# A change to a kernel

A Trainium2 kernel in Tile. Each change is traced through the code before it is run; then its result is given, and at the end why.

## The inputs

From the reference program:

~~~python
D_MODEL = 1024
BATCH = 1
SEQ = 1024
DEPTH = 2
DEC_BATCH = 1
DEC_SEQ = 64
PAST_LEN = 512
CHUNK = 64
Q_BLOCK = 128
N_EVEN = (DEPTH + 1) // 2
N_ODD = DEPTH // 2
EPS = 1e-6
SB_HEADS = 8
SB_DIM = 64
SB_WIDTH = SB_HEADS * SB_DIM
HG_HEADS = 4
HG_DK = 128
HG_DV = 128
HG_KW = HG_HEADS * HG_DK
HG_VW = HG_HEADS * HG_DV
EVEN_SPLITS = (SB_WIDTH, 2 * SB_WIDTH, 3 * SB_WIDTH, 3 * SB_WIDTH + HG_KW,
               3 * SB_WIDTH + 2 * HG_KW, 3 * SB_WIDTH + 2 * HG_KW + HG_VW)
EVEN_IN = 3 * SB_WIDTH + 2 * HG_KW + 2 * HG_VW
EVEN_OUT = SB_WIDTH + HG_VW
LRU_WIDTH = D_MODEL
LRU_BLOCKS = 8
LRU_BLK = LRU_WIDTH // LRU_BLOCKS
CONV_W = 4
C_SCALE = 8.0
D_FF = -(-8 * D_MODEL // (3 * 256)) * 256
N_MOD = 6
kernel_name = "hybrid_stickbreak_hgrn2_rglru_stream_step"
f32 = jnp.float32
~~~

The reference program's inputs, by name, type and shape:

~~~text
x_prompt: float32 [1, 1024, 1024]
x_sample: float32 [1, 64, 1024]
cache_sb_k: float32 [1, 1, 512, 8, 64]
cache_sb_v: float32 [1, 1, 512, 8, 64]
state_hgrn: float32 [1, 1, 4, 128, 128]
state_conv: float32 [1, 1, 3, 1024]
state_lru: float32 [1, 1, 1024]
c_prompt: float32 [1, 1024]
c_sample: float32 [1, 1024]
norm_mix: float32 [2, 1024]
norm_ffn: float32 [2, 1024]
w_ada: float32 [2, 1024, 6144]
b_ada: float32 [2, 6144]
w_in_even: float32 [1, 1024, 3584]
w_out_even: float32 [1, 1024, 1024]
hg_gnorm: float32 [1, 512]
hg_lb_logits: float32 [3, 512]
w_in_odd: float32 [1, 1024, 2048]
conv_w: float32 [1, 4, 1024]
conv_b: float32 [1, 1024]
lru_wa: float32 [1, 8, 128, 128]
lru_ba: float32 [1, 1024]
lru_wx: float32 [1, 8, 128, 128]
lru_bx: float32 [1, 1024]
lru_lambda: float32 [1, 1024]
w_out_odd: float32 [1, 1024, 1024]
ffn_wg: float32 [2, 1024, 2816]
ffn_wu: float32 [2, 1024, 2816]
ffn_wd: float32 [2, 2816, 1024]
final_norm: float32 [1024]
~~~

## The kernel

This version passes the check below. Parts that the changes do not touch are left out, as marked.

~~~python
from contextlib import ExitStack
import numpy as np
import concourse.bass as bass
import concourse.tile as tile
from concourse import mybir
from concourse._compat import with_exitstack
F32 = mybir.dt.float32
F32R = mybir.dt.float32r
U8 = mybir.dt.uint8
AF = mybir.ActivationFunctionType
ALU = mybir.AluOpType
P = 128
NP_ = 1024
NS = 64
NT = NP_ + NS
KD = 8
FF = 22
EPS = 1e-6
CH = [(0, 384), (384, 384), (768, 320)]
RNG = [[(0, 384, 0)], [(384, 384, 0)], [(768, 256, 0), (1024, 64, 1)]]
LEVELS = (1, 2, 4, 8, 16, 32)
SOON = 4000
LATE = 4000
# ... lines 24 to 26 left out
def hybrid_encoder(ctx: ExitStack, tc: tile.TileContext, I, O):
    nc = tc.nc
    V, S, G, PE = nc.vector, nc.scalar, nc.gpsimd, nc.tensor
    dma = nc.sync.dma_start
    const = ctx.enter_context(tc.tile_pool(name="const", bufs=1))
    unit = ctx.enter_context(tc.tile_pool(name="unit", bufs=8))
    wp = ctx.enter_context(tc.tile_pool(name="wp", bufs=2))
    psum = ctx.enter_context(tc.tile_pool(name="psum", bufs=2, space=bass.MemoryType.PSUM))
    dram = ctx.enter_context(tc.tile_pool(name="dram", bufs=1, space=bass.MemoryType.DRAM))
    def phase_pool(name):
        return tc.tile_pool(name=name, bufs=1, reuse_waits="tile")
    def soon():
        return tc.high_priority(offset=SOON)
    def later():
        return tc.high_priority(offset=-LATE)
    def bank(tag):
        return psum.tile([P, 512], F32, name="ps_" + tag, tag=tag, bufs={"mm": 2, "z": 2, "t": 2, "o": 2}[tag])
    def u(tag, dt=F32, name=None):
        return unit.tile([P, NT], dt, name=name or "u" + tag, tag="u" + tag)
    def split(src, hi, lo, lo_eng=None):
        S.copy(hi, src)
        (lo_eng or G).tensor_sub(lo, src, hi.bitcast(F32))
    def raw_tile():
        return wp.tile([P, 1024], F32, name="w_raw", tag="w_raw")
    def load_w(src, pool=None, tag="w"):
        pool = pool or wp
        raw = raw_tile()
        dma(raw, src)
        hi = pool.tile([P, 1024], F32R, name="w_hi", tag=tag + "_hi", bufs=2)
        lo = pool.tile([P, 1024], F32R, name="w_lo", tag=tag + "_lo", bufs=2)
        with soon():
            split(raw, hi, lo)
        return hi, lo
    def passes(w, h, k):
        hi, lo = w
        return ((hi, h[0][k]), (hi, h[1][k]), (lo, h[0][k]))
    tick = []
    def gemm_chunk(w, h, consume, ci, ks):
        c0, n = CH[ci]
        ps = bank("mm")
# ... lines 67 to 74 left out
        if tick:
            tick[0]()
    def gemm(w, h, consume, ks=range(KD)):
        for ci in range(3):
            gemm_chunk(w, h, consume, ci, ks)
    def gemm_group(blocks, h):
        for ci in range(3):
            for w, consume in blocks:
                gemm_chunk(w, h, consume, ci, range(KD))
    vec = const.tile([P, V_END], F32, name="vec")
    c_sb = const.tile([P, KD, 2], F32, name="c_sb")
    ident = const.tile([P, P], F32, name="ident")
    masks = const.tile([P, 6, P], U8, name="masks")
    causal = const.tile([P, P], F32, name="causal")
    strict = const.tile([P, P], F32, name="strict")
    ones = const.tile([P, P], F32, name="ones")
    eps = const.tile([P, 1], F32, name="eps")
    sc = const.tile([P, KD, 2], F32, name="sc")
    mods = [const.tile([P, 48, 2], F32, name=f"mods{l}") for l in range(2)]
    scale = [[const.tile([P, KD, 2], F32, name=f"scale{l}{i}") for i in range(2)] for l in range(2)]
# ... lines 95 to 100 left out
    def load_consts():
        dma(ident, I["ident"])
        dma(causal, I["causal"])
        dma(strict, I["strict"])
        mraw = raw_tile()
        dma(mraw[:, :768], I["masks"])
        V.tensor_copy(masks.rearrange("p a b -> p (a b)"), mraw[:, :768])
    def mod(l, i):
        return mods[l][:, i * KD:(i + 1) * KD, :]
    def finish_mods(l, i, j0=0, j1=KD):
        m = mods[l][:, i * KD + j0:i * KD + j1, :]
        b = vec[:, V_BADA + l * 48 + i * KD + j0:V_BADA + l * 48 + i * KD + j1]
        V.tensor_add(m, m, b.unsqueeze(2).to_broadcast([P, j1 - j0, 2]))
        if i in (2, 5):
            V.tensor_scalar_add(m, m, 1.0)
        if i in (1, 4):
            w = i // 3
            g = vec[:, V_NORM + (2 * l + w) * KD + j0:V_NORM + (2 * l + w) * KD + j1]
            V.scalar_tensor_tensor(scale[l][w][:, j0:j1, :], m, 1.0, g.unsqueeze(2).to_broadcast([P, j1 - j0, 2]),
                                   ALU.add, ALU.mult)
    def mods_pe(t):
        raw = raw_tile()
        dma(raw, I["ada0"][t])
        ps = bank("o")
        for k in range(KD):
            PE.matmul(ps[:, :2], raw[:, k * P:(k + 1) * P], sc[:, k, :], start=(k == 0), stop=(k == KD - 1))
        V.tensor_copy(mods[0][:, t, :], ps[:, :2])
    def load_cbc(pool, tag, v0, k0, nk):
        t = pool.tile([P, 2, nk], F32, name="cbc", tag=tag)
        dma(t, I["cT2"][:, k0:k0 + nk].partition_broadcast(P))
        for v in range(2):
            sg = raw_tile()
            S.activation(sg[:, :nk], t[:, v, :], AF.Sigmoid)
            V.tensor_mul(t[:, v, :], t[:, v, :], sg[:, :nk])
        return t
    def mods_dve(dst, row, cb, junk, k0, nk):
        raw = raw_tile()
        dma(raw[:, :nk], I["adaT"][row][:, k0:k0 + nk])
        for v in range(2):
            V.scalar_tensor_tensor(junk(), raw[:, :nk], 1.0, cb[:, v, :], ALU.mult, ALU.mult,
                                   accum_out=dst[:, v:v + 1])
    def slots(pool, tag, bufs, n, per, width=384):
        box = []
        def get():
            i = len(box) % (n * per)
            if len(box) < n * per and i % per == 0:
                get.tiles.append(pool.tile([P, per, width], F32, name="ntmp", tag=tag, bufs=bufs))
            box.append(0)
            return get.tiles[i // per][:, i % per, :]
        get.tiles = []
        return get
    def norm_stats(ci, x, tmp, keep=None):
        c0, n = CH[ci]
        accs = [tmp()[:, :n], tmp()[:, :n]]
        for k in range(KD):
            xs = x[k][:, c0:c0 + n]
            e = 1 if k in (1, 4, 7) else 0
            if k < 2:
                S.activation(accs[e], xs, AF.Square)
            else:
                sq = tmp()[:, :n]
                S.activation(sq, xs, AF.Square)
                (G if e else V).tensor_add(accs[e], accs[e], sq)
        ps = bank("o")
        for e in range(2):
            PE.matmul(ps[:, :n], ones, accs[e], start=(e == 0), stop=(e == 1))
        rs = (keep or tmp)()[:, :n]
        S.activation(rs, ps[:, :n], AF.Sqrt, bias=eps, scale=1.0 / 1024)
        V.reciprocal(rs, rs)
        return rs
    def norm_apply(ci, k, x, rs, l, w, h, tmp):
        c0, n = CH[ci]
        v = tmp()[:, :n]
        V.tensor_mul(v, x[k][:, c0:c0 + n], rs)
        for r0, rn, b in RNG[ci]:
            o = r0 - c0
            V.tensor_scalar(v[:, o:o + rn], v[:, o:o + rn], scale[l][w][:, k, b:b + 1],
                            mods[l][:, (3 * w) * KD + k, b:b + 1], ALU.mult, ALU.add)
        split(v, h[0][k][:, c0:c0 + n], h[1][k][:, c0:c0 + n])
    def new_h(hi_tag, lo_tag):
        return [u(hi_tag, F32R, "h_hi") for _ in range(KD)], [u(lo_tag, F32R, "h_lo") for _ in range(KD)]
    def norm_into(l, w, hi_tag, lo_tag, x, tmp):
        box = []
        def after(ci):
            if not box:
                box.append(new_h(hi_tag, lo_tag))
            rs = norm_stats(ci, x, tmp)
            for k in range(KD):
                norm_apply(ci, k, x, rs, l, w, box[0], tmp)
        return box, after
    def project(ws, hs, x, gate, after=None):
        nk = len(ws)
        for ci, (c0, n) in enumerate(CH):
            for m in range(KD):
                ps = bank("z" if m % 2 else "t")
                i = 0
                for (whi, wlo), (hhi, hlo) in zip(ws, hs):
                    for a, b in ((whi, hhi), (whi, hlo), (wlo, hhi)):
                        PE.matmul(ps[:, :n], a[:, m * P:(m + 1) * P], b[:, c0:c0 + n],
                                  start=(i == 0), stop=(i == 3 * nk - 1))
                        i += 1
                with soon():
                    for r0, rn, b in RNG[ci]:
                        V.scalar_tensor_tensor(x[m][:, r0:r0 + rn], ps[:, r0 - c0:r0 - c0 + rn], gate[:, m, b:b + 1],
                                               x[m][:, r0:r0 + rn], ALU.mult, ALU.add)
            if after is not None:
                after(ci)
    def ffn(l, x, h, fp, after):
        pend = []
        def down(fs, aft=None):
            ws = [load_w(I["wd"][l, f], fp, "wd") for f, _ in fs]
            project(ws, [hh for _, hh in fs], x, mod(l, 5), aft)
        def gate_up(f, wx=None):
            sg = {}
            hid = [None, None]
            def gate_c(ci, c0, n, ps):
                sg[ci] = fp.tile([P, 384], F32, name="sg", bufs=6 if f < 2 else 6)
                S.activation(sg[ci][:, :n], ps, AF.Silu)
            def up_c(ci, c0, n, ps):
                if hid[0] is None:
                    hid[:] = [fp.tile([P, NT], F32R, name="hid_hi", bufs=3), fp.tile([P, NT], F32R, name="hid_lo", bufs=3)]
                t = sg[ci][:, :n]
                V.tensor_mul(t, t, ps)
                split(t, hid[0][:, c0:c0 + n], hid[1][:, c0:c0 + n], V)
            pool, tag = (fp, "wd") if wx else (None, "w")
            wg = load_w(I["wg"][l, f], pool, tag)
            wu = load_w(I["wu"][l, f], pool, tag)
            return [(wg, gate_c), (wu, up_c)], (f, hid)
        b0, p0 = gate_up(0)
        b1, p1 = gate_up(1, True)
        gemm_group(b0 + b1, h)
        pend += [p0, p1]
        for f in range(2, FF):
            blocks, p = gate_up(f)
            for w, consume in blocks:
                gemm(w, h, consume)
            pend.append(p)
            if len(pend) == 3:
                down(pend[:2])
                pend = pend[2:]
        down(pend, after)
    o_dram = dram.tile([KD, P, NT], F32, name="o_dram")
    wi = I["w_in_even"]
    with phase_pool("mix") as mp:
        def sm(shape, name, dt=F32):
            return mp.tile(shape, dt, name=name, tag="sm", bufs=3)
        ntmp = lambda: sm([P, 384], "ntmp")
        btmp = slots(mp, "W", 4, 3, 5)
        x = [u("A", name="x") for _ in range(KD)]
        for c0, n in CH:
            for k in range(KD):
                dma(x[k][:, c0:c0 + n], I["xT"][:, k, c0:c0 + n])
        rs = [norm_stats(ci, x, btmp, ntmp) for ci in range(3)]
        h = new_h("B", "C")
        first = [wi[4], wi[8]]
        ws = []
        banks = {}
        for k in range(KD):
            mods_pe(k)
            mods_pe(KD + k)
            finish_mods(0, 0, k, k + 1)
            finish_mods(0, 1, k, k + 1)
            for ci in range(3):
                norm_apply(ci, k, x, rs[ci], 0, 0, h, btmp)
            if k == 0:
                ws = [load_w(s_) for s_ in first]
                for bi in range(2):
                    for ci in range(3):
                        banks[bi, ci] = bank(("mm", "mm", "t", "z", "z", "t")[3 * bi + ci])
            for bi in range(2):
                for ci, (c0, n) in enumerate(CH):
                    for i, (a, b) in enumerate(passes(ws[bi], h, k)):
                        PE.matmul(banks[bi, ci][:, :n], a[:, k * P:(k + 1) * P], b[:, c0:c0 + n],
                                  start=(k == 0 and i == 0), stop=(k == KD - 1 and i == 2))
        load_consts()
        def copy_to(dst):
            def c(ci, c0, n, ps):
                S.copy(dst[:, c0:c0 + n], ps)
            return c
        def attn_in(pr):
            kf, vf, qf = (u("A", name=nm) for nm in ("kf", "vf", "qf"))
            if pr == 0:
                for bi, t in enumerate((kf, vf)):
                    for ci, (c0, n) in enumerate(CH):
                        copy_to(t)(ci, c0, n, banks[bi, ci][:, :n])
            else:
                gemm(load_w(wi[4 + pr]), h, copy_to(kf))
                gemm(load_w(wi[8 + pr]), h, copy_to(vf))
            gemm(load_w(wi[pr]), h, copy_to(qf))
            dma(O["kT"][:, pr, :], kf)
            dma(O["vT"][:, pr, :], vf)
            return kf, vf, qf
        def attn_prep(pr, hh, kf, vf, qf):
            r = 64 * hh
            ck = sm([P, 512], "ck")
            dma(ck[r:r + 64], I["ckT"][r:r + 64, pr, :])
            cv = sm([P, 4, 64], "cv")
            dma(cv, I["cv"][:, :, pr * P + r:pr * P + r + 64])
            ks = mp.tile([P, 1600], F32R, name="ks", tag="kv", bufs=3)
            for d0, src in ((0, kf[:, :1024]), (1024, ck), (1536, kf[:, 1024:])):
                d1 = d0 + src.shape[1]
                S.copy(ks[r:r + 64, d0:d1], src[r:r + 64])
                G.tensor_sub(ks[64 - r:128 - r, d0:d1], src[r:r + 64], ks[r:r + 64, d0:d1].bitcast(F32))
            vs = mp.tile([P, 13, 2, 64], F32R, name="vs", tag="kv", bufs=3)
            S.copy(vs[:, 8:12, 0, :], cv)
            G.tensor_sub(vs[:, 8:12, 1, :], cv, vs[:, 8:12, 0, :].bitcast(F32))
            for tg in range(3):
                ps = bank("t").rearrange("p (a b) -> p a b", a=4)
                nt = 4 if tg < 2 else 1
                rows = P if tg < 2 else 64
                for a in range(nt):
                    c0 = (tg * 4 + a) * P
                    PE.transpose(ps[:rows, a, :], vf[:, c0:c0 + rows], ident)
                d0 = tg * 4 if tg < 2 else 12
                src = ps[:rows, 0:nt, r:r + 64]
                S.copy(vs[:rows, d0:d0 + nt, 0, :], src)
                V.tensor_sub(vs[:rows, d0:d0 + nt, 1, :], src, vs[:rows, d0:d0 + nt, 0, :].bitcast(F32))
            return ks, vs
        def attn_w(r, g, qf, ks):
            q0 = 256 * g
            nq = 256 if g < 4 else 64
            M = P if g < 4 else 64
            qs = mp.tile([P, 2, 256], F32R, name="qs", tag="qs", bufs=3)
            for rr in (r, 64 - r):
                S.copy(qs[rr:rr + 64, 0, :nq], qf[r:r + 64, q0:q0 + nq])
            for rr in (r, 64 - r):
                G.tensor_sub(qs[rr:rr + 64, 1, :nq], qf[r:r + 64, q0:q0 + nq], qs[r:r + 64, 0, :nq].bitcast(F32))
            subs = []
            for s in range(2 if g < 4 else 1):
                nk = (2 * g + s + 1) * P if g < 4 else 576
                k0 = 0 if g < 4 else 1024
                W = mp.tile([P, 2, 1024], F32, name="W", tag="W", bufs=4)
                for b0 in range(0, nk, 512):
                    bn = min(512, nk - b0)
                    z = bank("z")
                    for j in range(2):
                        PE.matmul(z[:M, :bn], qs[:, j, s * P:s * P + M], ks[:, k0 + b0:k0 + b0 + bn],
                                  start=(j == 0), stop=(j == 1))
                    S.activation(W[:M, 0, b0:b0 + bn], z[:M, :bn], AF.Sigmoid, scale=-0.125)
                    S.activation(W[:M, 1, b0:b0 + bn], z[:M, :bn], AF.Sigmoid, scale=0.125)
                om, be = W[:M, 0, :], W[:M, 1, :]
                d = nk - M
                V.tensor_tensor_scan(om[:, d:nk][:, ::-1], om[:, d:nk][:, ::-1], causal[:M, :M][:, ::-1],
                                     1.0, ALU.mult, ALU.max)
                G.tensor_mul(be[:, d:nk], be[:, d:nk], strict[:M, :M])
                if d:
                    V.tensor_tensor_scan(om[:, 0:d][:, ::-1], om[:, 0:d][:, ::-1], om[:, 0:d][:, ::-1],
                                         om[:, d:d + 1], ALU.mult, ALU.bypass)
                V.tensor_mul(be[:, 0:nk - 1], be[:, 0:nk - 1], om[:, 1:nk])
                subs.append(be)
            return subs
        def attn_o(pr, r, g, subs, vs):
            q0 = 256 * g
            nq = 256 if g < 4 else 64
            po = bank("o")
            if g < 4:
                tiles = [(kt, 256 if kt <= 2 * g else 128) for kt in range(2 * g + 2)]
                for t0 in range(0, len(tiles), 2):
                    pt = bank("t")
                    off = 0
                    for kt, _ in tiles[t0:t0 + 2]:
                        for s in range(2):
                            if kt <= 2 * g + s:
                                PE.transpose(pt[:, off:off + P], subs[s][:, kt * P:(kt + 1) * P], ident)
                                off += P
                    wt = mp.tile([P, 2, 512], F32R, name="wt", tag="wt", bufs=2)
                    S.copy(wt[:, 0, :off], pt[:, :off])
                    V.tensor_sub(wt[:, 1, :off], pt[:, :off], wt[:, 0, :off].bitcast(F32))
                    off = 0
                    for kt, w_ in tiles[t0:t0 + 2]:
                        for j in range(2):
                            PE.matmul(po[:, 256 - w_:256], vs[:, kt].rearrange("p a b -> p (a b)"),
                                      wt[:, j, off:off + w_], start=(kt == 0 and j == 0),
                                      stop=(kt == 2 * g + 1 and j == 1), skip_group_check=True)
                        off += w_
            else:
                pt = bank("t")
                for kt in range(5):
                    kn = P if kt < 4 else 64
                    PE.transpose(pt[:kn, kt * 64:kt * 64 + 64], subs[0][:, kt * P:kt * P + kn], ident[:64, :64])
                wt = mp.tile([P, 2, 512], F32R, name="wt", tag="wt", bufs=2)
                for rows, a, b in ((P, 0, 256), (64, 256, 320)):
                    S.copy(wt[:rows, 0, a:b], pt[:rows, a:b])
                    V.tensor_sub(wt[:rows, 1, a:b], pt[:rows, a:b], wt[:rows, 0, a:b].bitcast(F32))
                for kt in range(5):
                    kn = P if kt < 4 else 64
                    for j in range(2):
                        PE.matmul(po[:, :64], vs[:kn, 8 + kt].rearrange("p a b -> p (a b)"),
                                  wt[:kn, j, kt * 64:kt * 64 + 64], start=(kt == 0 and j == 0),
                                  stop=(kt == 4 and j == 1))
            ot = sm([64, 2, 256], "ot")
            with soon():
                S.copy(ot[:, 0, :nq], po[64:128, :nq])
                V.tensor_add(ot[:, 1, :nq], po[0:64, :nq], ot[:, 0, :nq])
            dma(o_dram[pr, r:r + 64, q0:q0 + nq], ot[:, 1, :nq])
        lb = const.tile([P, 4], F32, name="lb")
        olb = const.tile([P, 4], F32, name="olb")
        def hgrn_consts():
            lg = vec[:, V_LB:V_LB + 12].rearrange("p (r h) -> p r h", r=3)
            mx = sm([P, 4], "mx")
            e3 = sm([P, 3, 4], "e3")
            V.tensor_max(mx, lg[:, 0, :], lg[:, 1, :])
            V.tensor_max(mx, mx, lg[:, 2, :])
            V.tensor_sub(e3, lg, mx.unsqueeze(1).to_broadcast([P, 3, 4]))
            S.activation(e3, e3, AF.Exp)
            V.tensor_add(mx, e3[:, 0, :], e3[:, 1, :])
            V.tensor_add(mx, mx, e3[:, 2, :])
            V.reciprocal(mx, mx)
            V.tensor_mul(lb, e3[:, 0, :], mx)
            V.tensor_scalar(olb, lb, -1.0, 1.0, ALU.mult, ALU.add)
        def hgrn_in(hd):
            def un(name):
                if hd % 2 == 0 or name == "hvT":
                    return u("A", name=name)
                return mp.tile([P, NT], F32, name=name, tag="W", bufs=4)
            Q, K, F, gt, vf = (un(nm) for nm in ("hQ", "hK", "hF", "hg", "hvT"))
            def q_c(ci, c0, n, ps):
                t = ntmp()[:, :n]
                S.activation(t, ps, AF.Sigmoid)
                V.scalar_tensor_tensor(Q[:, c0:c0 + n], ps, 128.0 ** -0.5, t, ALU.mult, ALU.mult)
            def f_c(ci, c0, n, ps):
                S.activation(F[:, c0:c0 + n], ps, AF.Sigmoid)
                V.tensor_scalar(F[:, c0:c0 + n], F[:, c0:c0 + n], olb[:, hd:hd + 1], lb[:, hd:hd + 1],
                                ALU.mult, ALU.add)
                V.tensor_scalar(K[:, c0:c0 + n], F[:, c0:c0 + n], -1.0, 1.0, ALU.mult, ALU.add)
            def g_c(ci, c0, n, ps):
                S.activation(gt[:, c0:c0 + n], ps, AF.Sigmoid)
                V.tensor_mul(gt[:, c0:c0 + n], gt[:, c0:c0 + n], ps)
            gemm(load_w(wi[16 + hd]), h, f_c)
            gemm(load_w(wi[12 + hd]), h, q_c)
            gemm(load_w(wi[20 + hd]), h, copy_to(vf))
            gemm(load_w(wi[24 + hd]), h, g_c)
            return Q, K, F, gt, vf
        def hgrn(hd, Q, K, F, gt, vf):
            vt = mp.tile([P, 9, P], F32, name="vt", tag="kv", bufs=3)
            A = mp.tile([P, 9, P], F32, name="A", tag="kv", bufs=3)
            def tok_major(dst, src):
                for tg in range(3):
                    ps = bank("t").rearrange("p (a b) -> p a b", a=4)
                    nt = 4 if tg < 2 else 1
                    rows = P if tg < 2 else 64
                    for a in range(nt):
                        c0 = (tg * 4 + a) * P
                        PE.transpose(ps[:rows, a, :], src[:, c0:c0 + rows], ident)
                    S.copy(dst[:rows, tg * 4:tg * 4 + nt, :], ps[:rows, :nt, :])
            tok_major(vt, vf)
            def level(mask):
                out = []
                for tg in range(3):
                    ps = bank("z" if tg % 2 == 0 else "t").rearrange("p (a b) -> p a b", a=4)
                    nt = 4 if tg < 2 else 1
                    L = P if tg < 2 else 64
                    for a in range(nt):
                        c0 = (tg * 4 + a) * P
                        PE.matmul(ps[:L, a, :L], K[:, c0:c0 + L], Q[:, c0:c0 + L], start=True, stop=True)
                    out.append((A[:L, tg * 4:tg * 4 + nt, :L], ps[:L, :nt, :L], L, nt))
                return mask, out
            def merge(mask, out):
                for dst, src, L, nt in out:
                    if mask is None:
                        V.tensor_mul(dst, src, ident[:L, :L].unsqueeze(1).to_broadcast([L, nt, L]))
                    else:
                        V.copy_predicated(dst, masks[:L, mask, :L].unsqueeze(1).to_broadcast([L, nt, L]), src)
# ... lines 464 to 488 left out
            kt = mp.tile([P, 9, P], F32, name="kt", tag="wt", bufs=2)
            tok_major(kt, K)
            St = mp.tile([P, 10, P], F32, name="St", tag="wt", bufs=2)
# ... lines 492 to 506 left out
            for tg in range(3):
                po = bank("z")
                nt = 4 if tg < 2 else 1
                L = P if tg < 2 else 64
                for a in range(nt):
                    n = tg * 4 + a
                    c0 = n * P
                    po_n = po[:, a * P:a * P + L]
                    PE.matmul(po_n, vt[:L, n, :], A[:L, n, :L], start=True, stop=(n == 0))
                    if n > 0:
                        PE.matmul(po_n, St[:, n - 1, :] if n < 8 else hs0, Q[:, c0:c0 + L],
                                  start=False, stop=True)
                w_ = nt * L
                c0 = tg * 512
                sq = sm([P, 512], "hsq")[:, :w_]
                S.activation(sq, po[:, :w_], AF.Square)
                pn = bank("o")
                PE.matmul(pn[:, :w_], ones, sq, start=True, stop=True)
                S.activation(sq, pn[:, :w_], AF.Sqrt, bias=eps, scale=1.0 / 128)
                V.reciprocal(sq, sq)
                V.tensor_mul(sq, sq, po[:, :w_])
                V.scalar_tensor_tensor(sq, sq, vec[:, V_GN + hd:V_GN + hd + 1], gt[:, c0:c0 + w_], ALU.mult, ALU.mult)
                dma(o_dram[4 + hd, :, c0:c0 + w_], sq)
        part = const.tile([P, 24, 2], F32, name="part")
        def ada_part(k):
            cb = load_cbc(mp, "cb", 0, 256 * k, 256)
            dst = part if k else mods[0][:, 16:40, :]
            for r_ in range(24):
                mods_dve(dst[:, r_, :], r_, cb, lambda: sm([P, 256], "junk", mybir.dt.bfloat16), 256 * k, 256)
            if k:
                V.tensor_add(mods[0][:, 16:40, :], mods[0][:, 16:40, :], part)
        ins = {0: attn_in(0)}
        pend = None
        prep = attn_prep(0, 0, *ins[0])
        for hd in range(8):
            pr, hh = divmod(hd, 2)
            ks, vs = prep
            for g in range(5):
                subs = attn_w(64 * hh, g, ins[pr][2], ks)
                if pend:
                    attn_o(*pend)
                pend = (pr, 64 * hh, g, subs, vs)
                if g == 0 and hh == 0:
                    with later():
                        if pr < 3:
                            ins[pr + 1] = attn_in(pr + 1)
                        else:
                            hgrn_consts()
                            h_in = hgrn_in(0)
                if g == 2 and hd < 7:
                    prep = attn_prep((hd + 1) // 2, 1 - hh, *ins[(hd + 1) // 2])
        attn_o(*pend)
        for hd in range(4):
            nxt = None
            if hd < 3:
                with later():
                    nxt = hgrn_in(hd + 1)
            with later():
                ada_part(hd)
            hgrn(hd, *h_in)
            h_in = nxt
        for i in (2, 3, 4):
            finish_mods(0, i)
        x = [u("B", name="x") for _ in range(KD)]
        for k in range(KD):
            dma(x[k], I["xT"][:, k, :])
        box, after = norm_into(0, 1, "A", "C", x, slots(mp, "kv", 3, 3, 4))
        for g in range(4):
            hs, ws = [], []
            for j in range(2):
                kt = 2 * g + j
                if g < 3:
                    hi, lo = (u("C" if g < 2 else "A", F32R, nm) for nm in ("o_hi", "o_lo"))
                else:
                    hi, lo = (mp.tile([P, NT], F32R, name=nm, tag="W", bufs=4) for nm in ("o_hi", "o_lo"))
                for c0, n in ((0, 512), (512, 512), (1024, 64)):
                    raw = sm([P, 512], "o_raw")[:, :n]
                    dma(raw, o_dram[kt, :, c0:c0 + n])
                    split(raw, hi[:, c0:c0 + n], lo[:, c0:c0 + n], V)
                hs.append((hi, lo))
                ws.append(load_w(I["w_out_even"][kt]))
            project(ws, hs, x, mod(0, 2), after if g == 3 else None)
    with phase_pool("ffn0") as fp:
        ntmp = lambda: fp.tile([P, 384], F32, name="ntmp", bufs=10)
        cb = load_cbc(fp, "cb", 0, 0, 1024)
        todo = [(0, 5, j) for j in range(KD)] + [(1, i, j) for i in range(6) for j in range(KD)]
        def ada_some(n):
            for _ in range(min(n, len(todo))):
                l, i, j = todo.pop(0)
                t = i * KD + j
                mods_dve(mods[l][:, t, :], l * 48 + t - 16, cb,
                         lambda: fp.tile([P, 1024], mybir.dt.bfloat16, name="junk", bufs=1), 0, 1024)
                if j == KD - 1:
                    finish_mods(l, i)
        ada_some(8)
        box2, after = norm_into(1, 0, "A", "C", x, ntmp)
        cnt = [0]
        def ada_tick():
            cnt[0] += 1
            if cnt[0] > 12 and cnt[0] % 2 == 0:
                with later():
                    ada_some(1)
        tick.append(ada_tick)
        ffn(0, x, box[0], fp, after)
        tick.clear()
    h = box2[0]
    with phase_pool("odd") as gp:
        un = lambda name, dt=F32, w=NT: gp.tile([P, w], dt, name=name, tag="un", bufs=8)
        lam = vec[:, V_LAM:V_LAM + 8]
        ls, ls2, t1, t2, t3 = (gp.tile([P, 8], F32, name=nm) for nm in ("ls", "ls2", "t1", "t2", "t3"))
# ... lines 617 to 632 left out
        convp = gp.tile([P, KD, 3], F32, name="convp")
        convs = gp.tile([P, KD, 3], F32, name="convs")
        lrup = gp.tile([P, KD], F32, name="lrup")
        lrus = gp.tile([P, KD], F32, name="lrus")
        wio = I["w_in_odd"]
        OS = 1027
        def odd_in(j, wx=False):
            t = {}
            def g_c(ci, c0, n, ps):
                if "ge" not in t:
                    t["ge"] = un("ge")
                S.activation(t["ge"][:, c0:c0 + n], ps, AF.Gelu_apprx_tanh)
            def x_c(ci, c0, n, ps):
                if "xp" not in t:
                    t["xp"] = un("xp", F32, 1096)
                m = min(n, NP_ - c0)
                S.copy(t["xp"][:, 3 + c0:3 + c0 + m], ps[:, :m])
                if m < n:
                    S.copy(t["xp"][:, OS + 3:OS + 67], ps[:, m:n])
            pool, tag = (gp, "wx") if wx else (None, "w")
            return [(load_w(wio[8 + j], pool, tag), x_c), (load_w(wio[j], pool, tag), g_c)], t
        def odd_mid(j, t):
# ... lines 655 to 669 left out
            gw = gp.tile([P, 2, P], F32, name="gw", bufs=1)
            dma(gw[:, 0, :], I["lru_wa"][:, j, :])
            dma(gw[:, 1, :], I["lru_wx"][:, j, :])
            gwh = gp.tile([P, 2, P], F32R, name="gwh", bufs=2)
            gwl = gp.tile([P, 2, P], F32R, name="gwl", bufs=2)
# ... lines 675 to 679 left out
                def r_c(ci, c0, n, ps):
                    S.activation(tg[:, c0:c0 + n], ps, AF.Sigmoid, bias=bias)
# ... lines 682 to 699 left out
            hi = gp.tile([P, NT], F32R, name="o_hi", bufs=2)
            lo = gp.tile([P, NT], F32R, name="o_lo", bufs=2)
            split(ge, hi, lo)
            return hi, lo
        box, after = norm_into(1, 1, "A", "C", x, slots(gp, "un", 8, 6, 2))
        i0, t0 = odd_in(0)
        i1, t1_ = odd_in(1, True)
        gemm_group(i0 + i1, h)
        ts_ = [t0, t1_]
        hl = []
        for j in range(KD):
            hl.append(odd_mid(j, ts_[j]))
            if j + 2 < KD:
                blocks, t = odd_in(j + 2)
                for w, consume in blocks:
                    gemm(w, h, consume)
                ts_.append(t)
            if j % 2:
                ws = [load_w(I["w_out_odd"][j - 1 + i], gp, "wx") for i in range(2)]
                project(ws, hl, x, mod(1, 2), after if j == 7 else None)
                hl = []
        dma(O["convp"], convp)
        dma(O["convs"], convs)
        dma(O["lrup"], lrup)
        dma(O["lrus"], lrus)
    with phase_pool("ffn1") as fp:
        ntmp = lambda: fp.tile([P, 384], F32, name="ntmp", bufs=10)
        def final(ci):
            c0, n = CH[ci]
            rs = norm_stats(ci, x, ntmp)
            for k in range(KD):
                y = ntmp()[:, :n]
                V.scalar_tensor_tensor(y, x[k][:, c0:c0 + n], vec[:, V_NORM + 32 + k:V_NORM + 33 + k], rs,
                                       ALU.mult, ALU.mult)
                dma(O["yT"][:, k, c0:c0 + n], y)
        ffn(1, x, box[0], fp, final)
def _layout(i):
    t = np.ascontiguousarray
    g = {k: np.asarray(v) for k, v in i.items()}
    f = np.float32
    feat = lambda a: t(np.moveaxis(a.reshape(a.shape[:-1] + (-1, P)), -1, 0))
    d = {}
    x = np.concatenate([g["x_prompt"][0], g["x_sample"][0]], axis=0)
    d["xT"] = t(x.T.reshape(KD, P, NT).transpose(1, 0, 2))
    c = np.concatenate([g["c_prompt"], g["c_sample"]], axis=0)
    d["cT"] = t(c.T.reshape(KD, P, 2).transpose(1, 0, 2))
    d["cT2"] = t(c)
    blk = lambda w: t(w.reshape(KD, P, -1, P).transpose(2, 1, 0, 3).reshape(-1, P, KD * P))
    d["ada0"] = blk(g["w_ada"][0][:, :2048])
    aT = np.concatenate([g["w_ada"][0][:, 2048:], g["w_ada"][1]], axis=1)
    d["adaT"] = t(aT.T.reshape(80, P, 1024))
    d["w_in_even"] = blk(g["w_in_even"][0])
    d["w_out_even"] = t(g["w_out_even"][0].reshape(KD, P, 1024))
    d["w_in_odd"] = blk(g["w_in_odd"][0])
    d["w_out_odd"] = t(g["w_out_odd"][0].reshape(KD, P, 1024))
    d["wg"] = np.stack([blk(g["ffn_wg"][l]) for l in range(2)])
    d["wu"] = np.stack([blk(g["ffn_wu"][l]) for l in range(2)])
    d["wd"] = t(g["ffn_wd"].reshape(2, FF, P, 1024))
    d["lru_wa"] = t(g["lru_wa"][0].transpose(1, 0, 2))
    d["lru_wx"] = t(g["lru_wx"][0].transpose(1, 0, 2))
    d["ckT"] = t(g["cache_sb_k"][0, 0].reshape(512, 4, P).transpose(2, 1, 0))
    d["cv"] = t(g["cache_sb_v"][0, 0].reshape(4, P, 512).transpose(1, 0, 2))
    d["s0"] = t(g["state_hgrn"][0, 0].transpose(1, 0, 2))
    vs = [np.concatenate([feat(g["norm_mix"][0]), feat(g["norm_ffn"][0]), feat(g["norm_mix"][1]),
                          feat(g["norm_ffn"][1]), feat(g["final_norm"])], axis=1),
          feat(g["hg_lb_logits"]).reshape(P, 12), feat(g["hg_gnorm"][0]),
          t(feat(g["conv_w"][0]).transpose(0, 2, 1)).reshape(P, 32), feat(g["conv_b"][0]),
          feat(g["lru_ba"][0]), feat(g["lru_bx"][0]), feat(g["lru_lambda"][0]),
          feat(g["b_ada"]).reshape(P, 96), feat(g["state_lru"][0, 0]),
          t(feat(g["state_conv"][0, 0]).transpose(0, 2, 1)).reshape(P, 24)]
    d["vecs"] = np.concatenate(vs, axis=1)
    d["ident"] = np.eye(P, dtype=f)
    s_, q_ = np.arange(P)[:, None], np.arange(P)[None, :]
    d["causal"] = (q_ >= s_).astype(f)
    d["strict"] = (q_ < s_).astype(f)
    d["masks"] = t(np.stack([((s_ // (2 * m) == q_ // (2 * m)) & ((s_ // m) % 2 == 0) & ((q_ // m) % 2 == 1))
                             for m in LEVELS], axis=1).reshape(P, 768).astype(f))
    return d
_OUT = {"yT": (P, KD, NT), "kT": (P, 4, NT), "vT": (P, 4, NT), "Sp": (P, 4, P), "Ss": (P, 4, P),
        "convp": (P, KD, 3), "convs": (P, KD, 3), "lrup": (P, KD), "lrus": (P, KD)}
def kernel(**inputs):
    import concourse.bacc as _bacc
    from concourse.bass_utils import run_bass_kernel_spmd as _run
    d = _layout(inputs)
    nc = _bacc.Bacc("TRN2", target_bir_lowering=False, num_devices=1)
    ins = {k: nc.dram_tensor(f"in_{k}", a.shape, mybir.dt.from_np(a.dtype), kind="ExternalInput").ap()
           for k, a in d.items()}
    outs = {k: nc.dram_tensor(f"out_{k}", s, F32, kind="ExternalOutput").ap() for k, s in _OUT.items()}
    with tile.TileContext(nc) as tc:
        hybrid_encoder(tc, ins, outs)
    r = _run(nc, [{f"in_{k}": a for k, a in d.items()}], core_ids=[0]).results[0]
    o = {k: np.asarray(r[f"out_{k}"]) for k in _OUT}
    t = np.ascontiguousarray
    y = o["yT"].transpose(2, 1, 0).reshape(NT, 1024)
    k = o["kT"].transpose(2, 1, 0).reshape(NT, 8, 64)
    v = o["vT"].transpose(2, 1, 0).reshape(NT, 8, 64)
    conv = lambda a: t(a.transpose(2, 1, 0).reshape(1, 1, 3, 1024))
    lru = lambda a: t(a.T.reshape(1, 1, 1024))
    st = lambda a: t(a.transpose(1, 0, 2)[None, None])
    return (t(y[None, :NP_]), t(y[None, NP_:]), t(k[None, None, :NP_]), t(v[None, None, :NP_]), st(o["Sp"]),
            conv(o["convp"]), lru(o["lrup"]), t(k[None, None, NP_:]), t(v[None, None, NP_:]), st(o["Ss"]),
            conv(o["convs"]), lru(o["lrus"]))
~~~

## The check

Each version is built for the chip and then run in the instruction-level simulator with its race detector on. The run must end, and the outputs must be finite and agree with the reference within bounds. A version can fail by a data race, a semaphore race, a deadlock, NaN or inf, wrong values, a read of memory that it has not written, or a refusal by the build. The simulator fills memory that was never written with NaN and refuses most reads of bytes that still belong to an earlier tile. Tile gives a tile its slot at its first write; tiles of one tag take their slots in the order in which the code first writes them, while other ready work may be reordered; a deadlock over slots is found when the kernel is built.

## Change 1, to the kernel above

~~~diff
--- before.py
+++ after.py
@@ -6,6 +6,7 @@
 from concourse._compat import with_exitstack
 F32 = mybir.dt.float32
 F32R = mybir.dt.float32r
+BF16 = mybir.dt.bfloat16
 U8 = mybir.dt.uint8
 AF = mybir.ActivationFunctionType
 ALU = mybir.AluOpType
@@ -118,27 +119,23 @@
             g = vec[:, V_NORM + (2 * l + w) * KD + j0:V_NORM + (2 * l + w) * KD + j1]
             V.scalar_tensor_tensor(scale[l][w][:, j0:j1, :], m, 1.0, g.unsqueeze(2).to_broadcast([P, j1 - j0, 2]),
                                    ALU.add, ALU.mult)
-    def mods_pe(t):
-        raw = raw_tile()
+    def mods_pe(t, raw):
         dma(raw, I["ada0"][t])
         ps = bank("o")
         for k in range(KD):
             PE.matmul(ps[:, :2], raw[:, k * P:(k + 1) * P], sc[:, k, :], start=(k == 0), stop=(k == KD - 1))
-        V.tensor_copy(mods[0][:, t, :], ps[:, :2])
-    def load_cbc(pool, tag, v0, k0, nk):
-        t = pool.tile([P, 2, nk], F32, name="cbc", tag=tag)
-        dma(t, I["cT2"][:, k0:k0 + nk].partition_broadcast(P))
+        V.tensor_copy(mods[0][:, KD + t, :], ps[:, :2])
+    def load_cbc(t, sg):
+        dma(t, I["cT2"].partition_broadcast(P))
         for v in range(2):
-            sg = raw_tile()
-            S.activation(sg[:, :nk], t[:, v, :], AF.Sigmoid)
-            V.tensor_mul(t[:, v, :], t[:, v, :], sg[:, :nk])
+            S.activation(sg, t[:, v, :], AF.Sigmoid)
+            V.tensor_mul(t[:, v, :], t[:, v, :], sg)
         return t
-    def mods_dve(dst, row, cb, junk, k0, nk):
-        raw = raw_tile()
-        dma(raw[:, :nk], I["adaT"][row][:, k0:k0 + nk])
+    def mods_dve(l, t, cb, raw, junk):
+        dma(raw, I["adaT"][l * 48 + t])
         for v in range(2):
-            V.scalar_tensor_tensor(junk(), raw[:, :nk], 1.0, cb[:, v, :], ALU.mult, ALU.mult,
-                                   accum_out=dst[:, v:v + 1])
+            V.scalar_tensor_tensor(junk(), raw, 1.0, cb[:, v, :], ALU.mult, ALU.mult,
+                                   accum_out=mods[l][:, t, v:v + 1])
     def slots(pool, tag, bufs, n, per, width=384):
         box = []
         def get():
@@ -168,14 +165,17 @@
         S.activation(rs, ps[:, :n], AF.Sqrt, bias=eps, scale=1.0 / 1024)
         V.reciprocal(rs, rs)
         return rs
-    def norm_apply(ci, k, x, rs, l, w, h, tmp):
+    def norm_apply(ci, k, x, rs, l, w, h, tmp, act=False):
         c0, n = CH[ci]
         v = tmp()[:, :n]
         V.tensor_mul(v, x[k][:, c0:c0 + n], rs)
         for r0, rn, b in RNG[ci]:
             o = r0 - c0
-            V.tensor_scalar(v[:, o:o + rn], v[:, o:o + rn], scale[l][w][:, k, b:b + 1],
-                            mods[l][:, (3 * w) * KD + k, b:b + 1], ALU.mult, ALU.add)
+            A, B = scale[l][w][:, k, b:b + 1], mods[l][:, (3 * w) * KD + k, b:b + 1]
+            if act:
+                S.activation(v[:, o:o + rn], v[:, o:o + rn], AF.Identity, bias=B, scale=A)
+            else:
+                V.tensor_scalar(v[:, o:o + rn], v[:, o:o + rn], A, B, ALU.mult, ALU.add)
         split(v, h[0][k][:, c0:c0 + n], h[1][k][:, c0:c0 + n])
     def new_h(hi_tag, lo_tag):
         return [u(hi_tag, F32R, "h_hi") for _ in range(KD)], [u(lo_tag, F32R, "h_lo") for _ in range(KD)]
@@ -214,7 +214,7 @@
             sg = {}
             hid = [None, None]
             def gate_c(ci, c0, n, ps):
-                sg[ci] = fp.tile([P, 384], F32, name="sg", bufs=6 if f < 2 else 6)
+                sg[ci] = fp.tile([P, 384], F32, name="sg", bufs=4)
                 S.activation(sg[ci][:, :n], ps, AF.Silu)
             def up_c(ci, c0, n, ps):
                 if hid[0] is None:
@@ -252,16 +252,17 @@
                 dma(x[k][:, c0:c0 + n], I["xT"][:, k, c0:c0 + n])
         rs = [norm_stats(ci, x, btmp, ntmp) for ci in range(3)]
         h = new_h("B", "C")
-        first = [wi[4], wi[8]]
+        first = [wi[16], wi[12]]
         ws = []
         banks = {}
+        cb = load_cbc(mp.tile([P, 2, 1024], F32, name="cbc", tag="W", bufs=4), raw_tile())
         for k in range(KD):
-            mods_pe(k)
-            mods_pe(KD + k)
+            mods_pe(k, mp.tile([P, 1024], F32, name="raw_pe", tag="wt", bufs=2))
+            mods_dve(0, k, cb, mp.tile([P, 1024], F32, name="raw_dve", tag="kv", bufs=3), lambda: sm([P, 1024], "junk", BF16))
             finish_mods(0, 0, k, k + 1)
             finish_mods(0, 1, k, k + 1)
             for ci in range(3):
-                norm_apply(ci, k, x, rs[ci], 0, 0, h, btmp)
+                norm_apply(ci, k, x, rs[ci], 0, 0, h, btmp, True)
             if k == 0:
                 ws = [load_w(s_) for s_ in first]
                 for bi in range(2):
@@ -279,13 +280,8 @@
             return c
         def attn_in(pr):
             kf, vf, qf = (u("A", name=nm) for nm in ("kf", "vf", "qf"))
-            if pr == 0:
-                for bi, t in enumerate((kf, vf)):
-                    for ci, (c0, n) in enumerate(CH):
-                        copy_to(t)(ci, c0, n, banks[bi, ci][:, :n])
-            else:
-                gemm(load_w(wi[4 + pr]), h, copy_to(kf))
-                gemm(load_w(wi[8 + pr]), h, copy_to(vf))
+            gemm(load_w(wi[4 + pr]), h, copy_to(kf))
+            gemm(load_w(wi[8 + pr]), h, copy_to(vf))
             gemm(load_w(wi[pr]), h, copy_to(qf))
             dma(O["kT"][:, pr, :], kf)
             dma(O["vT"][:, pr, :], vf)
@@ -409,11 +405,7 @@
             V.tensor_mul(lb, e3[:, 0, :], mx)
             V.tensor_scalar(olb, lb, -1.0, 1.0, ALU.mult, ALU.add)
         def hgrn_in(hd):
-            def un(name):
-                if hd % 2 == 0 or name == "hvT":
-                    return u("A", name=name)
-                return mp.tile([P, NT], F32, name=name, tag="W", bufs=4)
-            Q, K, F, gt, vf = (un(nm) for nm in ("hQ", "hK", "hF", "hg", "hvT"))
+            Q, K, F, gt, vf = (u("A", name=nm) for nm in ("hQ", "hK", "hF", "hg", "hvT"))
             def q_c(ci, c0, n, ps):
                 t = ntmp()[:, :n]
                 S.activation(t, ps, AF.Sigmoid)
@@ -426,14 +418,19 @@
             def g_c(ci, c0, n, ps):
                 S.activation(gt[:, c0:c0 + n], ps, AF.Sigmoid)
                 V.tensor_mul(gt[:, c0:c0 + n], gt[:, c0:c0 + n], ps)
-            gemm(load_w(wi[16 + hd]), h, f_c)
-            gemm(load_w(wi[12 + hd]), h, q_c)
+            if hd == 0:
+                for bi, fn in enumerate((f_c, q_c)):
+                    for ci, (c0, n) in enumerate(CH):
+                        fn(ci, c0, n, banks[bi, ci][:, :n])
+            else:
+                gemm(load_w(wi[16 + hd]), h, f_c)
+                gemm(load_w(wi[12 + hd]), h, q_c)
             gemm(load_w(wi[20 + hd]), h, copy_to(vf))
             gemm(load_w(wi[24 + hd]), h, g_c)
             return Q, K, F, gt, vf
         def hgrn(hd, Q, K, F, gt, vf):
-            vt = mp.tile([P, 9, P], F32, name="vt", tag="kv", bufs=3)
-            A = mp.tile([P, 9, P], F32, name="A", tag="kv", bufs=3)
+            vt = mp.tile([P, 9, P], F32, name="vt", tag="W", bufs=4)
+            A = mp.tile([P, 9, P], F32, name="A", tag="W", bufs=4)
             def tok_major(dst, src):
                 for tg in range(3):
                     ps = bank("t").rearrange("p (a b) -> p a b", a=4)
@@ -527,54 +524,44 @@
                 V.tensor_mul(sq, sq, po[:, :w_])
                 V.scalar_tensor_tensor(sq, sq, vec[:, V_GN + hd:V_GN + hd + 1], gt[:, c0:c0 + w_], ALU.mult, ALU.mult)
                 dma(o_dram[4 + hd, :, c0:c0 + w_], sq)
-        part = const.tile([P, 24, 2], F32, name="part")
-        def ada_part(k):
-            cb = load_cbc(mp, "cb", 0, 256 * k, 256)
-            dst = part if k else mods[0][:, 16:40, :]
-            for r_ in range(24):
-                mods_dve(dst[:, r_, :], r_, cb, lambda: sm([P, 256], "junk", mybir.dt.bfloat16), 256 * k, 256)
-            if k:
-                V.tensor_add(mods[0][:, 16:40, :], mods[0][:, 16:40, :], part)
-        ins = {0: attn_in(0)}
+        def ada_part(n):
+            cb = load_cbc(mp.tile([P, 2, 1024], F32, name="cbc", tag="W", bufs=4),
+                          mp.tile([P, 1024], F32, name="cbs", tag="W", bufs=4))
+            for t in range(16 + 8 * n, 24 + 8 * n):
+                mods_dve(0, t, cb, mp.tile([P, 1024], F32, name="ada_raw", tag="W", bufs=4),
+                         lambda: sm([P, 1024], "junk", BF16))
+            finish_mods(0, 2 + n)
+        hgrn_consts()
+        h_in = hgrn_in(0)
         pend = None
-        prep = attn_prep(0, 0, *ins[0])
-        for hd in range(8):
-            pr, hh = divmod(hd, 2)
-            ks, vs = prep
-            for g in range(5):
-                subs = attn_w(64 * hh, g, ins[pr][2], ks)
-                if pend:
-                    attn_o(*pend)
-                pend = (pr, 64 * hh, g, subs, vs)
-                if g == 0 and hh == 0:
-                    with later():
-                        if pr < 3:
-                            ins[pr + 1] = attn_in(pr + 1)
-                        else:
-                            hgrn_consts()
-                            h_in = hgrn_in(0)
-                if g == 2 and hd < 7:
-                    prep = attn_prep((hd + 1) // 2, 1 - hh, *ins[(hd + 1) // 2])
+        for st in range(4):
+            with later():
+                a_in = attn_in(st)
+            if st < 3:
+                with later():
+                    ada_part(st)
+            hgrn(st, *h_in)
+            prep = attn_prep(st, 0, *a_in)
+            for hh in range(2):
+                ks, vs = prep
+                for g in range(5):
+                    subs = attn_w(64 * hh, g, a_in[2], ks)
+                    if pend:
+                        attn_o(*pend)
+                    pend = (st, 64 * hh, g, subs, vs)
+                    if g == 0 and hh == 0 and st < 3:
+                        with later():
+                            h_in = hgrn_in(st + 1)
+                    if g == 2 and hh == 0:
+                        prep = attn_prep(st, 1, *a_in)
         attn_o(*pend)
-        for hd in range(4):
-            nxt = None
-            if hd < 3:
-                with later():
-                    nxt = hgrn_in(hd + 1)
-            with later():
-                ada_part(hd)
-            hgrn(hd, *h_in)
-            h_in = nxt
-        for i in (2, 3, 4):
-            finish_mods(0, i)
         x = [u("B", name="x") for _ in range(KD)]
         for k in range(KD):
             dma(x[k], I["xT"][:, k, :])
         box, after = norm_into(0, 1, "A", "C", x, slots(mp, "kv", 3, 3, 4))
         for g in range(4):
             hs, ws = [], []
-            for j in range(2):
-                kt = 2 * g + j
+            for kt in (4 + g, g):
                 if g < 3:
                     hi, lo = (u("C" if g < 2 else "A", F32R, nm) for nm in ("o_hi", "o_lo"))
                 else:
@@ -582,28 +569,26 @@
                 for c0, n in ((0, 512), (512, 512), (1024, 64)):
                     raw = sm([P, 512], "o_raw")[:, :n]
                     dma(raw, o_dram[kt, :, c0:c0 + n])
-                    split(raw, hi[:, c0:c0 + n], lo[:, c0:c0 + n], V)
+                    split(raw, hi[:, c0:c0 + n], lo[:, c0:c0 + n])
                 hs.append((hi, lo))
                 ws.append(load_w(I["w_out_even"][kt]))
             project(ws, hs, x, mod(0, 2), after if g == 3 else None)
     with phase_pool("ffn0") as fp:
-        ntmp = lambda: fp.tile([P, 384], F32, name="ntmp", bufs=10)
-        cb = load_cbc(fp, "cb", 0, 0, 1024)
+        ntmp = lambda: fp.tile([P, 384], F32, name="ntmp", bufs=8)
+        cb = load_cbc(fp.tile([P, 2, 1024], F32, name="cbc"), fp.tile([P, 1024], F32, name="junk"))
         todo = [(0, 5, j) for j in range(KD)] + [(1, i, j) for i in range(6) for j in range(KD)]
         def ada_some(n):
             for _ in range(min(n, len(todo))):
                 l, i, j = todo.pop(0)
-                t = i * KD + j
-                mods_dve(mods[l][:, t, :], l * 48 + t - 16, cb,
-                         lambda: fp.tile([P, 1024], mybir.dt.bfloat16, name="junk", bufs=1), 0, 1024)
+                mods_dve(l, i * KD + j, cb, fp.tile([P, 1024], F32, name="ada_raw"),
+                         lambda: fp.tile([P, 1024], BF16, name="junk"))
                 if j == KD - 1:
                     finish_mods(l, i)
-        ada_some(8)
         box2, after = norm_into(1, 0, "A", "C", x, ntmp)
         cnt = [0]
         def ada_tick():
             cnt[0] += 1
-            if cnt[0] > 12 and cnt[0] % 2 == 0:
+            if cnt[0] <= 8 or cnt[0] % 2 == 0:
                 with later():
                     ada_some(1)
         tick.append(ada_tick)
@@ -723,7 +708,7 @@
         dma(O["lrup"], lrup)
         dma(O["lrus"], lrus)
     with phase_pool("ffn1") as fp:
-        ntmp = lambda: fp.tile([P, 384], F32, name="ntmp", bufs=10)
+        ntmp = lambda: fp.tile([P, 384], F32, name="ntmp", bufs=8)
         def final(ci):
             c0, n = CH[ci]
             rs = norm_stats(ci, x, ntmp)
@@ -745,9 +730,9 @@
     d["cT"] = t(c.T.reshape(KD, P, 2).transpose(1, 0, 2))
     d["cT2"] = t(c)
     blk = lambda w: t(w.reshape(KD, P, -1, P).transpose(2, 1, 0, 3).reshape(-1, P, KD * P))
-    d["ada0"] = blk(g["w_ada"][0][:, :2048])
-    aT = np.concatenate([g["w_ada"][0][:, 2048:], g["w_ada"][1]], axis=1)
-    d["adaT"] = t(aT.T.reshape(80, P, 1024))
+    d["ada0"] = blk(g["w_ada"][0][:, 1024:2048])
+    aT = np.concatenate([g["w_ada"][0], g["w_ada"][1]], axis=1)
+    d["adaT"] = t(aT.T.reshape(96, P, 1024))
     d["w_in_even"] = blk(g["w_in_even"][0])
     d["w_out_even"] = t(g["w_out_even"][0].reshape(KD, P, 1024))
     d["w_in_odd"] = blk(g["w_in_odd"][0])
@@ -785,7 +770,7 @@
     ins = {k: nc.dram_tensor(f"in_{k}", a.shape, mybir.dt.from_np(a.dtype), kind="ExternalInput").ap()
            for k, a in d.items()}
     outs = {k: nc.dram_tensor(f"out_{k}", s, F32, kind="ExternalOutput").ap() for k, s in _OUT.items()}
-    with tile.TileContext(nc) as tc:
+    with tile.TileContext(nc, schedule_with_timeline_sim=True) as tc:
         hybrid_encoder(tc, ins, outs)
     r = _run(nc, [{f"in_{k}": a for k, a in d.items()}], core_ids=[0]).results[0]
     o = {k: np.asarray(r[f"out_{k}"]) for k in _OUT}
~~~

### Trace

1. Diff in order.
 - `BF16` alias is added.
 - `mods_pe(t, raw)` takes its raw tile and writes `mods[0][:, KD + t, :]`. PSUM tag "o" is unchanged.
 - `load_cbc(t, sg)` takes its tiles. `mods_dve(l, t, cb, raw, junk)` reads `adaT[l * 48 + t]` and accumulates into `mods[l][:, t, v]`.
 - `norm_apply` gains `act`, a ScalarE Identity with pointer scale and bias.
 - `sg` in `ffn` goes from 6 buffers to 4.
 - Prologue: `first` becomes `wi[16], wi[12]`; a `cbc` is taken from tag "W"; shift columns come from `mods_dve` with raw on "kv" and junk on "sm"; `mods_pe` raw is on "wt".
 - `attn_in` drops its pr == 0 case; `hgrn_in` takes five "A" unit tiles and consumes `banks` at hd == 0.
 - `hgrn`: `vt` and `A` move from "kv" to "W".
 - `ada_part(n)` is rewritten; the attention and hgrn loops are interleaved per `st`.
 - Output projection order becomes `(4 + g, g)`; its split moves to GpSimd.
 - ffn0 and ffn1: `ntmp` drops to 8 buffers; new cbc, ada_raw and junk tiles; the tick rule changes.
 - Host: `ada0` covers columns 1024:2048, `adaT` has 96 rows; the timeline-sim scheduling flag is added.

2. Modulation indices. `blk(w_ada[0][:, 1024:2048])` gives 8 blocks; `mods_pe(k)` for k = 0..7 writes columns 8..15, which is i = 1 (scale). `mods_dve(0, k, ...)` for k = 0..7 reads rows 0..7 and writes columns 0..7, i = 0 (shift). `ada_part(n)` for n = 0, 1, 2 covers 16..23, 24..31, 32..39, with `finish_mods(0, 2..4)`. ffn0 covers layer 0 columns 40..47 and layer 1 rows 48..95. Every column has one writer, and the host row count 96 matches.

3. `act=True`: `S.activation(v, v, AF.Identity, bias=B, scale=A)`. It computes func(scale * in + bias); the Trainium skill's ScalarE page allows per-partition [128,1] pointers for both. `A` is `scale[l][w]`, written by `finish_mods(0, 1, k, k + 1)`, and `B` is the shift. Same affine value as the old `tensor_scalar`. This closes.

4. Prologue slots of tag "W", 4 buffers. `btmp = slots(mp, "W", 4, 3, 5)` makes at most 3 tiles and keeps them until the last `norm_apply`. The new `cbc` is the fourth, [P, 2, 1024] F32 = 8192 bytes, the size of the attention `W`. Three plus one is four, so `cbc` finds a slot. The "kv" raw rotates over 3 and "wt" over 2, neither otherwise held here. These close.

5. Prologue slots of tag "sm". Who holds them when the k loop starts? The definition, untouched by any hunk, is `return mp.tile(shape, dt, name=name, tag="sm", bufs=3)`, and `ntmp = lambda: sm([P, 384], "ntmp")`. The statistics line is `rs = [norm_stats(ci, x, btmp, ntmp) for ci in range(3)]`. Inside, `rs = (keep or tmp)()[:, :n]` with keep = ntmp, so each call takes one "sm" tile, first written by the Sqrt activation. Three calls take three tiles: rs[0], rs[1], rs[2]. All 3 slots are occupied.

6. When are they released? `norm_apply(ci, k, x, rs[ci], ...)` reads `rs[ci]` in `V.tensor_mul(v, x[k][:, c0:c0 + n], rs)` for k = 0..7. rs[0] is last read by `norm_apply(0, 7, ...)`, and likewise the other two. A slot is therefore free only after k = 7.

7. New user of "sm" in the loop: `mods_dve(0, k, cb, ..., lambda: sm([P, 1024], "junk", BF16))`. At k = 0, v = 0, `junk()` asks for a fourth "sm" tile, whose first write is the `scalar_tensor_tensor` that also gives `accum_out=mods[0][:, 0, 0:1]`. It cannot start until an rs tile is released, that is after `norm_apply(ci, 7)`.

8. Can `norm_apply(ci, 7)` run without that instruction? It reads `mods[0][:, 7, b:b + 1]` as the bias `B`, written by `mods_dve(0, 7, ...)` and then `finish_mods(0, 0, 7, 8)`. `mods_dve(0, 7)` needs its own "sm" junk, later in the tag's order than the junk of k = 0. More exactly, the `tensor_mul` reading rs at k = 7 writes a `btmp` piece, one of 15, reused cyclically, so it too trails earlier pieces. Is the rs read itself blocked, rather than only the affine?

9. Count the pieces. `norm_stats` draws 2 accumulators plus 6 squares, 8 per chunk, so 24 draws before the loop; `norm_apply` draws 3 per k, so 24 over the loop. From k = 0 to k = 7 the draws are numbers 24 to 47; number 39 (k = 5) reuses the piece of number 24 (k = 0, ci = 0). That overwrite must wait for the k = 0 affine and `split` reads, which wait for `mods[0][:, 0, :]`, which waits for the junk slot. So the k = 5 `tensor_mul`, and those after it on the same pieces, cannot run first. The k = 7 reads, numbers 45, 46 and 47, reuse pieces 0, 1, 2 of the ring, last used by numbers 30, 31, 32 at k = 2, whose affines need `mods_dve(0, 2)` and its junk. The cycle is closed: junk(k=0) waits for rs, rs waits for the k = 7 multiply, that waits for k = 2's affine, that waits for junk(k=2), which follows junk(k=0) in the tag.

10. Could another order break it, with junk written before rs[2]? First writes of one tag follow code order, and all three rs lie ahead of any junk. In the old prologue `mods_pe` used `raw_tile()` and PSUM "o" only, so no "sm" draw fell inside the rs lifetime; that explains why the passing version could hold all three.

11. Banks at the new consumer. Prefix banks are mm, mm, t for block 0 and z, z, t for block 1. `hgrn_in(0)` consumes block 0 by `f_c` (wi[16]) and block 1 by `q_c` (wi[12]), before any further gemm draw in code. `q_c` draws "sm" after the prefix. Consistent.

12. Main loop "W": at st = 1 the pending attention holds 2 slots, `cbc` and `cbs` take 2, `cbs` frees for the raw tiles, then `vt` and `A` follow the finished `cbc`. Units on "A": 5 for hgrn plus 3 for attention make 8. No circle found in the printed lines; parts of `hgrn` are left out.

13. ffn0: the F32 "junk" and BF16 "junk" share one buffer in sequence, `cbc` remains alive, `ada_raw` has one buffer. The old first eight ticks replace `ada_some(8)`, ahead of `down`. Nothing fails earlier than the prologue.

14. Weighing: the "sm" cycle is met in the prologue on every schedule, since slot order in a tag follows the code. A deadlock over slots is found at the build. Forecast: the build reports a deadlock before any value is computed.

Verdict before the run: it deadlocks (chance of passing: 3 in 100).

### Result

The version deadlocked.

~~~text
DeadlockException: Deadlock detected!
Tile raw_dve_398 (needed by I-399, InstDMACopy from kernel.py::135) is waiting for a slot of tag 'kv' of pool 'mix' (bufs=3); all of that tag's slots are held by raw_dve_224, raw_dve_294, raw_dve_346.
Tile cbc_1116 (needed by I-1118, InstDMACopy from kernel.py::129) is waiting for a slot of tag 'W' of pool 'mix' (bufs=4); all of that tag's slots are held by cbc_205, ntmp_126, ntmp_135, ntmp_150.
Tile junk_226 (needed by I-227, InstTensorScalarPtr from kernel.py::137) is waiting for a slot of tag 'sm' of pool 'mix' (bufs=3); all of that tag's slots are held by ntmp_145, ntmp_166, ntmp_186.
Tile w_raw_862 (needed by I-863, InstDMACopy from kernel.py::55) is waiting for a slot of tag 'w_raw' (without tag= or offset=, a tile's tag is its name) of pool 'wp' (bufs=2); all of that tag's slots are held by w_raw_688, w_raw_772.
Tile w_hi_690 (needed by I-692, InstTensorCopy from kernel.py::48) is waiting for a slot of tag 'w_hi' (without tag= or offset=, a tile's tag is its name) of pool 'wp' (bufs=2); all of that tag's slots are held by w_hi_248, w_hi_254.
If the tiles on a line above must be live at the same time, raise bufs= for their tag or give some of them another tag.
  line 773, in kernel: with tile.TileContext(nc, schedule_with_timeline_sim=True) as tc:
~~~

## Trying a fix

Steps 5 to 9 found this fault. The message's junk_226 waits for tag 'sm' (bufs=3), held by ntmp_145, ntmp_166 and ntmp_186, the three kept rs tiles. The prologue junk needs slots outside "sm"; "qs" has three idle ones of 2048 bytes.

~~~diff
--- before.py
+++ after.py
@@ -259,5 +259,6 @@
         for k in range(KD):
             mods_pe(k, mp.tile([P, 1024], F32, name="raw_pe", tag="wt", bufs=2))
-            mods_dve(0, k, cb, mp.tile([P, 1024], F32, name="raw_dve", tag="kv", bufs=3), lambda: sm([P, 1024], "junk", BF16))
+            mods_dve(0, k, cb, mp.tile([P, 1024], F32, name="raw_dve", tag="kv", bufs=3),
+                     lambda: mp.tile([P, 1024], BF16, name="junk", tag="qs", bufs=3))
             finish_mods(0, 0, k, k + 1)
             finish_mods(0, 1, k, k + 1)
~~~

Each prologue junk is dead after its own instruction, and "qs" is first used otherwise in `attn_w`, so the shift columns no longer wait for rs. A BF16 junk takes 2048 bytes, as a `qs` tile does, so no space is added. The waits on "kv", "W" and `w_raw` should dissolve with it. `ada_part` draws its junk from "sm" after the rs tiles have died. The main risk is a second circle in the interleaved loops, partly in left-out lines, or the ffn0 space total. Chance of passing: 77 in 100.

The patched version passed the check.

The run confirms that `junk` on "sm" was the fault and that no other deadlock was left; the patched version was not run on a chip. The patch cures the fault: each `junk` takes a slot of "qs", which no `rs` tile holds, and nothing of the change is given up. The cause's "needs slots outside "sm"" is too narrow: one more buffer for "sm" would also free it, if the space allows; moving the `rs` tiles is another place to mend.

## Why change 1 failed

A tile takes its slot at its first write, in code order within its tag, so a tile drawn in a loop cannot wait for tiles of its own tag that are read until the loop's last trip when those reads depend on it. The rule is in the check's text. Before the change nothing in that k loop drew from "sm": `mods_pe` used `raw_tile()` and bank "o".

On a chip. The build stops while the instructions are being ordered, so no program exists and nothing reaches a chip.

The trace in hindsight. Steps 5 to 9 decided it, and their counts hold.

Step 12 is false in "the pending attention holds 2 slots": at st = 1 the pending entry is g = 4, where `range(2 if g < 4 else 1)` gives one `W`. Step 13 is false in "The old first eight ticks": `cnt[0] <= 8` is added by the change; the old rule began past 12.

Step 12 marked `hgrn` as partly left out. The patched version's pass settles that no other deadlock was left.

To carry over. When a change adds a draw from a tag inside a loop, count, against the tag's buffers, the tiles of that tag drawn earlier and still to be read after the new draw, and check whether those reads depend on it.
